# A change to a kernel

A Trainium2 kernel in raw Bass. Each change is traced through the code before it is run; then its result is given, and at the end why.

## The inputs

From the reference program:

~~~python
D_MODEL = 1024
BATCH = 1
SEQ = 256
DEPTH = 1
CHUNK = 64
MEM_LEN = 256
FOX_HEADS = 8
FOX_HEAD_DIM = 64
FOX_WIDTH = FOX_HEADS * FOX_HEAD_DIM
POOL_WIDTH = D_MODEL - FOX_WIDTH
POOL_WINDOWS = (2, 4, 8, 16)
POOL_GROUPS = len(POOL_WINDOWS)
POOL_GROUP_DIM = POOL_WIDTH // POOL_GROUPS
IN_COLS = 3 * FOX_WIDTH + POOL_WIDTH + FOX_HEADS
MEM_HEADS = 4
MEM_HEAD_DIM = 128
MEM_WIDTH = MEM_HEADS * MEM_HEAD_DIM
D_FF = ((-(-8 * D_MODEL // 3) + 255) // 256) * 256
Q_BLOCK = 128
EPS = 1e-6
DEPTH_2 = 2
N_A_LAYERS = DEPTH_2 // 2
N_B_LAYERS = DEPTH_2 - N_A_LAYERS
HEAD_DIM = 64
N_HEADS = D_MODEL // (2 * HEAD_DIM)
D_FF_2 = 2816
CONV_WIDTH = 3
NORM_EPS = 1e-6
_drawn_inputs = setup_inputs
def setup_inputs(seed=0):
    out = dict(first_inputs(seed))
    for name, value in second_inputs(seed + 1).items():
        if name != "x":
            out[name + "_2"] = value
    return out
def setup_inputs(seed=0):
    import zlib
    import numpy as np
    out = dict(_drawn_inputs(seed))
    spreads = {}
    factors = {'g_q_fox': 3.135,
     'g_k_fox': 3.151,
     'g_mem_q': 6.713,
     'g_mem_kv': 4.337,
     'g_q_mem': 6.553,
     'g_k_mem': 6.325,
     'g_ffn': 5.26,
     'kv_norm_g_2': 28.392,
     'attn_subln_g_2': 39.512,
     'norm_g_2': 6.601,
     'attn_lambda_2': 8.0}
    for name, (base, spread) in spreads.items():
        noise = np.random.default_rng([zlib.crc32(name.encode()), seed]).standard_normal(out[name].shape)
        drawn = base * np.exp(spread * noise) if base else spread * noise
        out[name] = __import__('jax').numpy.asarray(drawn.astype(out[name].dtype))
    for name, factor in factors.items():
        out[name] = (out[name] * factor).astype(out[name].dtype)
    return out
~~~

## The kernel

This version passes the check below. Parts that the changes do not touch are left out, as marked.

~~~python
import math
from contextlib import ExitStack
import numpy as np
import concourse.bass as bass
from concourse import mybir
F32 = mybir.dt.float32
F32R = mybir.dt.float32r
ALU = mybir.AluOpType
ACT = mybir.ActivationFunctionType
AX = mybir.AxisListType
P = 128
S = 256
TOKS = S // P
D = 1024
KD = D // P
HALF = 512
FOX_H, FOX_DH = 8, 64
MEM_H, MEM_DH = 4, 128
DIFF_H, DIFF_DH = 8, 64
# ... lines 20 to 24 left out
RING = 3
UNIT = 2048
U_MEMKV, U_IN, U_OUT, U_MQ, U_MO = 0, 4, 12, 16, 18
U_FFN = (20, 53, 102, 143, 184)
U_CIN, U_COUT, U_KV, U_Q, U_O = 86, 98, 135, 176, 180
# ... lines 30 to 43 left out
ST = {n: i for i, n in enumerate(["mem", "h0", "h1", "h2", "h3", "y0", "h4", "y1", "h5", "y2", "h6", "y3",
# ... lines 45 to 56 left out
def build(nc, a, out):
    lambda_init = 0.8 - 0.6 * math.exp(-0.3)
    SUB_M = 1.0 / (1.0 - lambda_init) ** 2
    slopes = [2.0 ** (-8.0 * (h + 1) / DIFF_H) for h in range(DIFF_H)]
    ctx = ExitStack()
    with ctx:
        def sb(name, shape, dt=F32):
            return ctx.enter_context(nc.sbuf_tensor(name, shape, dt))
        def sem(name):
            return ctx.enter_context(nc.semaphore(name))
# ... lines 67 to 69 left out
        xhi = sb("xt_hi", [P, KD, S], F32R)
        xlo = sb("xt_lo", [P, KD, S], F32R)
        h = sb("h", [P, TOKS, D])
        nat = sb("nat", [P, TOKS, D])
        Z = sb("Z", [P, TOKS, 4 * HALF])
        QT = sb("QT", [P, 8, S])
        KT = sb("KT", [P, 8, S])
# ... lines 77 to 79 left out
        ahi = sb("act_hi", [P, 2 * S], F32R)
        alo = sb("act_lo", [P, 2 * S], F32R)
# ... lines 82 to 86 left out
        tmp = sb("tmp", [P, TOKS, HALF])
        gpost = sb("gpost", [P, 2, D])
        gains = sb("gains", [P, 176])
        grow1 = sb("grow1", [P, P])
        grow2 = sb("grow2", [P, P])
        ident = sb("ident", [P, P])
# ... lines 93 to 99 stand in the diff
        wfhi = sb("wf_hi", [P, KD, FOX_H], F32R)
        wflo = sb("wf_lo", [P, KD, FOX_H], F32R)
        bf = sb("b_forget", [P, FOX_H])
        lamp = sb("lamp", [P, 4, DIFF_DH])
# ... lines 104 to 106 left out
        RS = sb("row_rstd", [P, len(ST), TOKS])
        HS = sb("head_squares", [P, 5, 16])
        HV = sb("head_var", [P, 5, 16])
        HR = sb("head_rstd", [P, 5, 16])
# ... lines 111 to 117 stand in the diff
        linv = sb("exp_inv", [P, 32])
        scores = [work[:, 384 * i:384 * i + 384] for i in range(4)]
        probs = [work[:, 1536 + 384 * i:1920 + 384 * i] for i in range(4)]
# ... lines 121 to 137 left out
        B = [ctx.enter_context(nc.psum_tensor(f"B{i}", [P, HALF], F32)) for i in range(6)]
        T = [ctx.enter_context(nc.psum_tensor(f"T{i}", [P, HALF], F32)) for i in range(2)]
        PAIR = [(B[0], B[1]), (B[2], B[3]), (B[4], B[5])]
        TURN = [T[0], T[1], B[4], B[5]]
        GU = PAIR[2]
        w_loaded = [sem(f"w_loaded{s}") for s in range(RING)]
        w_hi, w_lo, w_used = sem("w_hi_written"), sem("w_lo_written"), sem("w_unit_used")
        in_mem = [sem(f"mem_tok{t}_in") for t in range(TOKS)]
        in_x, in_id, in_small, in_const = sem("x_in"), sem("ident_in"), sem("small_in"), sem("const_in")
        in_gain, in_mgain = sem("gain_rows_in"), sem("memory_gain_row_in")
        gain_T, gain_ok = sem("gains_turned"), sem("gains_ready")
        post_in = [sem(f"post_gain{i}_in") for i in range(2)]
        t_done, xt_hi, xt_lo = sem("chunk_turned"), sem("xt_hi_written"), sem("xt_lo_written")
        ssq, rstd = sem("row_squares_summed"), sem("row_rstd_ready")
        h_up = sem("h_part_updated")
        tok0_done = sem("sum_tok0_half_done")
        mq_tok0 = sem("memory_queries_tok0_done")
        ev_a, ev_d = sem("group_evacuated_tok0"), sem("group_evacuated_tok1")
# ... lines 156 to 163 stand in the diff
                                                    sem("exp_done"), sem("probs_turned"), sem("probs_T_out"),
# ... lines 165 to 170 stand in the diff
                                                  sem("act_hi_written"), sem("act_lo_written"))
        conv_p, conv_t, conv_u, conv_c, conv_x = (sem("conv_product_ready"), sem("conv_turned"), sem("conv_u_out"),
                                                  sem("conv_taps_summed"), sem("conv_x_ready"))
        dve_step, act_step, pool_step = sem("dve_step"), sem("act_step"), sem("pool_step")
# ... lines 175 to 181 stand in the diff
        HN_D = 5
        @block.sync
        def _(sp):
            def load(u, slot, parts):
                if not (isinstance(u, int) and u < RING):
                    sp.wait_ge(w_lo, u - RING + 1)
                for dst, src in parts:
                    sp.dma_start(dst, src).then_inc(w_loaded[slot], 16)
            def k_unit(u, w, k0, col):
                v = w.rearrange("(k p) f -> p k f", p=P)
                r = raw[u % RING][:, :].rearrange("p (k c) -> p k c", k=4)
                load(u, u % RING, [(r[:, i:i + 2, :], v[:, k0 + i:k0 + i + 2, col:col + HALF]) for i in (0, 2)])
# ... lines 194 to 240 left out
        def _(pool):
# ... lines 242 to 253 left out
                for c in range(2):
                    pool.dma_start(grow2[r:r + 1, 64 * c:64 * c + 64], a[n]).then_inc(in_gain, 16)
            pool.dma_start(grow2[47:48, :], a["g_q_mem"]).then_inc(in_gain, 16)
# ... lines 257 to 262 stand in the diff
            with nc.allow_non_contiguous_dma(reason="8 columns of w_in"):
                pool.dma_start(wf[:, :, :], a["w_in"][0].rearrange("(k p) f -> p k f", p=P)[:, :, 2048:2056])\
                    .then_inc(in_small, 16)
            pool.dma_start(bf[:, :], a["b_forget"][0].partition_broadcast(P)).then_inc(in_small, 16)
            pool.dma_start(wpool[:, :, :], a["w_pool"][0].rearrange("g c d -> c g d")).then_inc(in_small, 16)
            pool.dma_start(lamp[:, :, :], a["attn_lambda_2"][0].partition_broadcast(P)).then_inc(in_small, 16)
            for dst, name in ((tri, "c_tri"), (foxmask, "c_mask"), (dist, "c_dist"), (sel, "c_sel"), (cnt16, "c_cnt")):
                full = (slice(None),) * len(dst.shape)
                pool.dma_start(dst[full], a[name][full]).then_inc(in_const, 16)
# ... lines 272 to 276 left out
            def windows():
                pool.wait_ge(pt_out, 2)
                pool.wait_ge(in_const, 80)
                for g, w in enumerate(WINDOWS):
                    if g == 0:
                        pool.wait_ge(pads_ok, 3)
                    src = poolT[:, g, :]
                    for level in range(g + 1):
                        d = 1 << level
                        dst = win[level % 2]
                        link(pool.tensor_tensor(dst[:, PAD:PAD + S], src[:, PAD:PAD + S], src[:, PAD - d:PAD + S - d],
                                                ALU.add))
                        src = dst
# ... lines 290 to 294 left out
            def rsqrt(dst, var, src, scale, eps, done):
                link(pool.tensor_scalar(var, src, scale, eps, ALU.mult, ALU.add))
                pool.tensor_tensor(dst, var, mhalf[:, 0:dst.shape[1]], ALU.pow).then_inc(done, 1)
            def row_stat(name, m=1.0):
                s = ST[name]
                for t in range(TOKS):
                    pool.wait_ge(ssq, 4 * s + 2 * t + 2)
                    v = SV[:, s, t:t + 1]
                    link(pool.tensor_tensor(v, SS[:, s, t, 0:1], SS[:, s, t, 1:2], ALU.add))
                    rsqrt(RS[:, s, t:t + 1], v, v, m / D, m * EPS, rstd)
            def head_stat(n, count, dh, m=1.0):
                pool.wait_ge(hn_sum, n + 1)
# ... lines 307 to 312 stand in the diff
            head_stat(1, TOKS * FOX_H, FOX_DH)
            head_stat(2, TOKS * FOX_H, FOX_DH)
            windows()
            row_stat("h1")
            for t in range(TOKS):
# ... lines 318 to 321 left out
                pool.tensor_tensor(HR[:, 3, c], HV[:, 3, c], RS[:, ST["h1"], t:t + 1].to_broadcast([P, MEM_H]),
                                   ALU.mult).then_inc(hn_r, 1)
# ... lines 324 to 327 left out
            for n, g in enumerate((2, 4)):
                pool.wait_ge(ev_a, EV_CIN + g + 1)
                pool.wait_ge(ev_d, EV_CIN + g + 1)
                pool.tensor_tensor(conv_places[g - 1], conv_places[g - 1], conv_places[g], ALU.mult).then_inc(conv_p, 1)
            row_stat("y1")
            post_gain(2, 0, 5)
# ... lines 334 to 340 stand in the diff
            for g in range(2):
                c = slice(8 * g, 8 * g + 8)
                l0 = lsum[:, 16 * g:16 * g + 16].rearrange("p (h c t) -> p c t h", c=2, t=2)[:, 0]
                pool.wait_ge(at_e, D_E + 16 * (g + 1))
                e = epsl[:, c].rearrange("p (t h) -> p t h", t=2)
                link(pool.tensor_tensor(e, l0, l0, ALU.mult))
                pool.tensor_scalar(epsl[:, c], epsl[:, c], SUB_M * EPS, 0.0, ALU.mult, ALU.add).then_inc(eps_l, 1)
# ... lines 348 to 357 left out
        def _(act):
# ... lines 359 to 367 left out
            def split_at(*units):
                for u in units:
                    if u < UNITS:
                        split(u, u % RING, u // RING)
            def turned_hi(name, gain_cols, t, k0=0, k1=KD):
                for k in range(k0, min(k1, CHUNKS[name])):
# ... lines 374 to 376 left out
                    act.activation(xhi[:, k, t * P:t * P + P], TURN[k // 2][:, (k % 2) * P:(k % 2) * P + P], ACT.Copy,
                                   scale=gains[:, g:g + 1]).then_inc(xt_hi, 1)
# ... lines 379 to 401 left out
            def evac(e, u_last, dst, pair, stat):
                act.wait_ge(w_used, u_last + 1)
                act.wait_ge(rstd, 2 * ST[stat] + 1)
                act.activation(dst, pair[0][:, :], ACT.Copy, scale=RS[:, ST[stat], 0:1]).then_inc(ev_a, 1)
            def head_square(n, src, e):
                act.wait_ge(ev_a, e + 1)
                act.wait_ge(ev_d, e + 1)
# ... lines 409 to 418 stand in the diff
            act.wait_ge(gain_ok, 2)
            turned_hi("mem", lambda k: G_MEMKV + k, 0)
            split_at(1)
            tok_squares("mem", lambda t, half: nat[:, t, half * HALF:half * HALF + HALF], 0, [(in_mem[0], 16)] * 2)
            turned_hi("mem", lambda k: G_MEMKV + k, 1)
            split_at(2)
            tok_squares("mem", lambda t, half: nat[:, t, half * HALF:half * HALF + HALF], 1, [(in_mem[1], 16)] * 2)
            split_at(3, 4)
            evac(EV_MEMKV, 1, nat[:, 0, 0:HALF], PAIR[0], "mem")
# ... lines 428 to 441 stand in the diff
            split_at(8, 9)
            evac(EV_IN + 1, 7, Z[:, 0, 512:1024], PAIR[1], "h0")
            head_square(2, Z[:, :, 512:1024], EV_IN + 1)
            act.wait_ge(f_out, 3)
            act.activation(fl[:, 2, :], fl[:, 1, :], ACT.Exp, scale=-1.0).then_inc(f_act, 1)
            act.wait_ge(f_act, 1)
            act.activation(fl[:, 3, :], fl[:, 2, :], ACT.Ln, bias=1.0).then_inc(f_act, 1)
            act.wait_ge(lam_ok, 2)
            act.activation(lam4[:, 2:4], lam4[:, 0:2], ACT.Exp).then_inc(lam_ok, 1)
            split_at(10)
            heads_out(HT_KM, memKT[:, 0:2, :], G_KM)
            split_at(11)
            evac(EV_IN + 2, 9, Z[:, 0, 1024:1536], PAIR[2], "h0")
# ... lines 455 to 460 stand in the diff
            act.wait_ge(pads_ok, 3)
            act.activation(poolT[:, 0:2, PAD:PAD + S], T[0][:, :].rearrange("p (c t) -> p c t", c=2), ACT.Copy)\
                .then_inc(pt_out, 1)
            def probs_out(r0, i, cols):
                act.wait_ge(at_r, r0 + i + 1)
# ... lines 466 to 482 stand in the diff
            for t in range(TOKS):
                act.activation(nat[:, t, HALF:D], B[t][:, :], ACT.Copy).then_inc(py_out, 1)
# ... lines 485 to 489 left out
            for t in range(TOKS):
                act.wait_ge(*((w_used, U_MQ + 2) if t else (mq_tok0, 1)))
                act.wait_ge(rstd, 2 * ST["h1"] + t + 1)
                act.wait_ge(hn_sum, 3)
                act.activation(SQ[:, t * HALF:t * HALF + HALF], PAIR[0][t][:, :], ACT.Square,
                               scale=RS[:, ST["h1"], t:t + 1]).then_inc(hn_sq, 1)
# ... lines 496 to 498 left out
            for i in range(MEM_H + 1):
                if i < MEM_H:
                    act.wait_ge(at_x, M_X + i + 1)
                    for t in range(TOKS):
                        col = 2 * i + t
# ... lines 504 to 511 left out
            def ffn(f, stat, reader, gain, squares=True):
# ... lines 513 to 515 left out
                def gate_of(j, u, pair):
# ... lines 517 to 519 left out
                    for t in range(TOKS):
                        act.activation(gate[:, t, :], pair[t][:, 0:256], ACT.Silu,
                                       scale=RS[:, ST[stat], t:t + 1]).then_inc(gate_ok, 1)
# ... lines 523 to 546 left out
            def conv_u_out(p):
# ... lines 548 to 554 left out
                for k in (2 * p, 2 * p + 1):
                    ins = act.activation(convx[:, k, :], u[:, k % 2, :], ACT.Copy,
                                         scale=gains[:, G_CONV + 16 + k:G_CONV + 17 + k])
# ... lines 558 to 594 left out
            sum_squares("y3", "q", U_FFN[3] + 32)
            turned("q", lambda k: n2(1, 2) + k, U_Q, lambda t: h_squares("h7", "q", t))
            split_at(U_Q + 3)
            evac(EV_Q, U_Q + 1, Z[:, 0, 0:HALF], PAIR[0], "h7")
# ... lines 599 to 606 stand in the diff
            for i in range(DIFF_H + 1):
                if i < DIFF_H:
# ... lines 609 to 615 stand in the diff
                    o_squares(0, 0)
                    o_squares(0, 1)
# ... lines 618 to 628 left out
        def _(dve):
# ... lines 630 to 638 left out
            def split_at(*units):
                for u in units:
                    if u < UNITS:
                        split(u, u % RING)
# ... lines 643 to 662 left out
            def evac(e, u_last, dst, pair, stat):
                dve.wait_ge(w_used, u_last + 1)
                dve.wait_ge(rstd, 2 * ST[stat] + 2)
                dve.tensor_scalar(dst, pair[1][:, :], RS[:, ST[stat], 1:2], None, ALU.mult).then_inc(ev_d, 1)
# ... lines 667 to 670 left out
            def head_scale(n, x, heads, dh):
                dve.wait_ge(hn_r, n + 1)
                v = x.rearrange("p t (h d) -> p t h d", d=dh)
                for t in range(TOKS):
                    r = HR[:, n, t * heads:(t + 1) * heads].unsqueeze(2).to_broadcast([P, heads, dh])
                    dve.tensor_tensor(v[:, t], v[:, t], r, ALU.mult).then_inc(hn_x, 1)
# ... lines 677 to 686 stand in the diff
                    dve.wait_ge(*((w_used, u_last + 1) if t else (tok0_done, 2 * H_UP[reader] + half + 1)))
                    part = h[:, t, half * HALF:half * HALF + HALF]
                    dve.tensor_tensor(part, part, PAIR[half][t][:, :], ALU.add).then_inc(h_up, 1)
            def post_update(b, stat, reader, t):
# ... lines 691 to 694 left out
                for half in range(2):
                    c = slice(half * HALF, half * HALF + HALF)
                    dve.wait_ge(ssq, 4 * ST[stat] + 2 * t + half + 1)
# ... lines 698 to 709 left out
            dve.tensor_copy(gains[:, G_MEMKV:G_MEMKV + 8], T[0][:, 0:8]).then_inc(gain_ok, 1)
# ... lines 711 to 716 left out
            dve.tensor_copy(gains[:, 0:G_ROWS1], T[0][:, 0:G_ROWS1]).then_inc(gain_ok, 1)
            dve.tensor_copy(gains[:, G_ROWS1 + 8:G_ROWS1 + G_ROWS2], T[0][:, 136:128 + G_ROWS2]).then_inc(gain_ok, 1)
            dve.wait_ge(gain_ok, 4)
            for g, dh in ((G_QF, FOX_DH), (G_QM, MEM_DH)):
                dve.tensor_scalar(gains[:, g:g + 1], gains[:, g:g + 1], dh ** -0.5, None, ALU.mult).then_inc(gain_ok, 1)
            dve.wait_ge(gain_ok, 6)
# ... lines 723 to 754 stand in the diff
            split_at(10)
            heads_out(HT_KM, memKT[:, 2:4, :], G_KM)
            split_at(11)
            evac(EV_IN + 2, 9, Z[:, 1, 1024:1536], PAIR[2], "h0")
            heads_out(HT_QF, QT[:, 2:4, :], G_QF)
            split_at(12)
# ... lines 761 to 775 stand in the diff
            for i in range(FOX_H):
                dve.wait_ge(at_s, i + 1)
                if i >= 4:
                    dve.wait_ge(at_e, 2 * (i - 3))
                for t, c0, c1 in ((0, 0, 128), (1, 128, 384)):
                    dve.scalar_tensor_tensor(out=scores[i % 4][:, c0:c1], in0=B[i % 4][:, c0:c1],
# ... lines 782 to 788 stand in the diff
                dve.wait_ge(at_v, v0 + heads)
                r = linv[:, 0:count].rearrange("p (h t) -> p t h", t=2)
                for t in range(TOKS):
                    dve.tensor_tensor(nat[:, t, 0:HALF].rearrange("p (h d) -> p h d", d=dh),
                                      B[4 + t][:, :].rearrange("p (h d) -> p h d", d=dh),
                                      r[:, t].unsqueeze(2).to_broadcast([P, heads, dh]), ALU.mult).then_inc(at_o, 1)
# ... lines 795 to 906 left out
            for g in range(4):
# ... lines 908 to 912 left out
                evac(EV_KV + g, U_KV + 2 * g + 1, kv_places[g][:, 1, :], PAIR[KV_PAIR[g]], "h6")
            ffn(3, "h6", "ffn3", n2(1, 0))
            turned("q", lambda k: n2(1, 2) + k, U_Q, lambda t: post_update(3, "y3", "q", t))
            split_at(U_Q + 3)
# ... lines 917 to 924 stand in the diff
                dve.wait_ge(at_e, D_E + 4 * i + 4)
                link(dve.reciprocal(linv[:, l1], lsum[:, l1]))
                link(dve.scalar_tensor_tensor(out=linv[:, l0], in0=lsum[:, l0], scalar=lam4[:, 0:1], in1=linv[:, l1],
                                              op0=ALU.mult, op1=ALU.mult))
                for t, c0, c1 in ((0, 0, 128), (1, 128, 384)):
                    dve.scalar_tensor_tensor(out=p0[:, c0:c1], in0=p1[:, c0:c1],
                                             scalar=linv[:, 4 * i + t:4 * i + t + 1], in1=p0[:, c0:c1],
                                             op0=ALU.mult, op1=ALU.add).then_inc(at_a, 1)
            def o_sum(g, t):
# ... lines 934 to 938 left out
                dve.scalar_tensor_tensor(out=HV[:, 4, c], in0=HS[:, 4, c], scalar=SUB_M / (2 * DIFF_DH),
                                         in1=epsl[:, c], op0=ALU.mult, op1=ALU.add).then_inc(hn_sum, 1)
            def o_norm(g, t):
                c = slice(8 * g + 4 * t, 8 * g + 4 * t + 4)
                dve.wait_ge(hn_r, HN_D + 2 * g + t + 1)
# ... lines 944 to 964 stand in the diff
                if i == 6:
                    o_norm(0, 0)
# ... lines 967 to 980 left out
        def _(pe):
# ... lines 982 to 989 left out
            def product(bank, s, c, k, t, first, last):
                x = slice(t * P, t * P + P)
                pe.matmul(bank[:, :], xlo[:, k, x], whi[s][:, c], start=first, stop=False)
                pe.matmul(bank[:, :], xhi[:, k, x], wlo[s][:, c], start=False, stop=False)
                return pe.matmul(bank[:, :], xhi[:, k, x], whi[s][:, c], start=False, stop=last)
            def columns(k):
                return slice(k % 4 * HALF, k % 4 * HALF + HALF)
            def k_unit(u, banks, k0):
                pe.wait_ge(w_lo, u + 1)
                for k in range(k0, k0 + 4):
                    for t in range(TOKS):
                        ins = product(banks[t], u % RING, columns(k), k, t, k == 0, k == KD - 1)
                ins.then_inc(w_used, 1)
            def group(u, banks):
                k_unit(u, banks, 0)
                k_unit(u + 1, banks, 4)
            def first_group(u, name, banks, src, waits, halves=False, tok0=None):
                for j in range(2 if halves else 4):
                    turn(name, 0, j, src, waits)
                for t in range(TOKS):
                    for k in range(KD):
# ... lines 1011 to 1021 left out
                        if t == 0 and k in (5, 7):
                            turn(name, 1, k - 5, src, waits)
                            turn(name, 1, k - 4, src, waits)
            def last_group(u, banks):
                for t in range(TOKS):
                    for k in range(KD):
                        if t == 0 and k % 4 == 0:
                            pe.wait_ge(w_lo, u + k // 4 + 1)
                        ins = product(banks[t], (u + k // 4) % RING, columns(k), k, t, k == 0, k == KD - 1)
                        if t and k % 4 == 3:
                            ins.then_inc(w_used, 1)
                        if t == 0 and k in (0, KD - 1):
                            ins.then_inc(tok0_done, 1)
            def h_waits(reader):
                return lambda t, half: [(h_up, h_ready(reader, t, half))]
# ... lines 1037 to 1049 stand in the diff
                pe.wait_ge(ht_d, n + 1)
            pe.wait_ge(in_id, 16)
            pe.wait_ge(in_mgain, 16)
            pe.transpose(T[0][:, 0:8], grow2[0:8, :], ident[0:8, 0:8]).then_inc(gain_T, 1)
# ... lines 1054 to 1058 left out
            pe.transpose(T[0][:, 128:128 + G_ROWS2], grow2[0:G_ROWS2, :], ident[0:G_ROWS2, 0:G_ROWS2])\
                .then_inc(gain_T, 1)
            k_unit(U_MEMKV + 3, PAIR[1], 4)
# ... lines 1062 to 1078 stand in the diff
            heads_turn(HT_KM, nat)
            k_unit(U_IN + 5, PAIR[2], 4)
            t_free_heads(HT_KM)
            pe.wait_ge(hn_x, 4)
            heads_turn(HT_QF, Z[:, :, 0:512])
            evacuated(EV_IN)
            k_unit(U_IN + 6, PAIR[0], 0)
# ... lines 1086 to 1100 stand in the diff
            evacuated(EV_IN + 2)
            for b in range(2):
                for c in range(2):
                    for t in range(TOKS):
                        col = 1024 + (2 * b + c) * P
# ... lines 1106 to 1116 left out
            def fox_scores(i):
                c, r = i // 2, slice(64 * (i % 2), 64 * (i % 2) + 64)
                if i >= 4:
                    pe.wait_ge(at_m, 2 * (i - 3))
# ... lines 1121 to 1133 stand in the diff
            fox_scores(2)
            for i in range(FOX_H):
                pe.wait_ge(at_e, 2 * i + 2)
# ... lines 1137 to 1202 left out
            def ffn(f, reader, waits):
# ... lines 1204 to 1211 left out
                def down(slot, t, half, first=False, last=False):
                    hi, lo = (last_hi, last_lo) if last else (ahi, alo)
# ... lines 1214 to 1264 left out
            def conv_feed(p, is_b):
                if not is_b:
                    pe.wait_ge(conv_p, p // 2 + 1)
                    src = Z[:, :, 512:1024] if p < 2 else Z[:, :, 1536:2048]
                    if p >= 2:
                        pe.wait_ge(conv_x, p - 1)
                else:
                    evacuated(EV_CIN + (0 if p < 2 else 5))
                    src = Z[:, :, 0:512] if p < 2 else nat[:, :, 512:1024]
# ... lines 1274 to 1320 left out
            heads_turn(HT_KD + 1, Z[:, :, 512:1024])
            k_unit(U_KV + 7, PAIR[KV_PAIR[3]], 4)
            t_free_heads(HT_KD + 1)
# ... lines 1324 to 1362 stand in the diff
            first_group(U_O, "ao", PAIR[0], nat, lambda t, half: [(at_o, 4 + 2 * (half + 1) if half == 0 else 7 + t)],
                        halves=True)
# ... lines 1365 to 1370 left out
def constants():
    p, t = np.arange(P), np.arange(S)
    ones = np.float32(1.0)
    tri = np.stack([(j * P + p[:, None] <= t[None, :]) for j in range(TOKS)], axis=1).astype(np.float32)
# ... lines 1375 to 1383 stand in the diff
        "c_tri": tri,
        "c_mask": np.where(gap >= 0, 0.0, NEG).astype(np.float32),
        "c_dist": np.where(gap >= 0, -gap, NEG).astype(np.float32),
# ... lines 1387 to 1402 left out
~~~

## The check

Each version is built for the chip and then run in the instruction-level simulator with its race detector on. The run must end, and the outputs must be finite and agree with the reference within bounds. A version can fail by a data race, a semaphore race, a deadlock, NaN or inf, wrong values, a read of memory that it has not written, or a refusal by the build. The simulator fills memory that was never written with NaN and refuses most reads of bytes that still belong to an earlier tile.

## Change 1, to the kernel above

~~~diff
--- before.py
+++ after.py
@@ -93,7 +93,11 @@
         tri = sb("tri", [P, TOKS, S])
         foxmask = sb("foxmask", [P, 384])
         dist = sb("dist", [P, 384])
-        sel = tmp[0:FOX_H, :, :].rearrange("p t (h c) -> p (t h) c", c=P)
+        distr = sb("dist_rounded", [P, 384], F32R)
+        CK = 32 + FOX_H
+        sel = tmp[0:CK, :, :].rearrange("p t (h c) -> p (t h) c", c=P)
+        selr = [t[0:CK, :].rearrange("p (h c) -> p h c", c=P) for t in (ahi, alo)]
+        slopeI = [t[:, :].rearrange("p (h c) -> p h c", c=P) for t in (ahi, alo)]
         cnt16 = sb("cnt16", [P, 4, 16])
         wpool = sb("wpool", [P, 4, P])
         wf = sb("wf", [P, KD, FOX_H])
@@ -111,7 +115,9 @@
         mhalf = sb("minus_half", [P, 16])
         fl = sb("forget", [P, 4, 16])
         cn = sb("cum_nat", [P, TOKS, FOX_H])
-        cT = sb("cum_T", [FOX_H, S])
+        fT = sb("forget_T", [FOX_H, S])
+        logf = sb("log_f", [P, TOKS, CK])
+        cT = sb("cum_T", [CK, S], F32R)
         nmax = sb("neg_max", [P, 32])
         lsum = sb("exp_sum", [P, 32])
         epsl = sb("eps_sum2", [P, 16])
@@ -156,8 +162,9 @@
         hn_sq, hn_sum, hn_r, hn_x = sem("head_squared"), sem("head_summed"), sem("head_rstd"), sem("head_normed")
         ht, ht_a, ht_d = sem("heads_turned"), sem("heads_T_bank0_out"), sem("heads_T_bank1_out")
         wf_hi_s, wf_lo_s = sem("wf_hi_written"), sem("wf_lo_written")
-        f_done, f_out, f_act, f_log = sem("f_product"), sem("f_logit_out"), sem("f_exp_ln"), sem("f_log_ready")
-        c_done, c_out = sem("cumsum_done"), sem("cumsum_out")
+        f_done, f_raw, f_out, f_act, f_log = sem("f_product"), sem("f_product_out"), sem("f_logit_out"), sem("f_exp_ln"), sem("f_log_ready")
+        c_done, c_out, c_hi = sem("cumsum_done"), sem("cumsum_out"), sem("cumsum_hi_written")
+        logf_0, sel_ok = sem("log_f_zeroed"), sem("selectors_ready")
         pt_done, pt_out = sem("pool_turned"), sem("pool_T_out")
         mixed_ok, py_done, py_out = sem("pool_mixed"), sem("pool_product"), sem("pool_out")
         at_s, at_m, at_x, at_e, at_r, at_c, at_v = (sem("scores_done"), sem("scores_masked"), sem("row_max_ready"),
@@ -165,6 +172,7 @@
                                                     sem("values_done"))
         at_o, at_a = sem("attention_out"), sem("diff_probs_ready")
         pads_ok = sem("pool_pads_zero")
+        alibi_ok = sem("alibi_ready")
         eps_l = sem("eps_sum2_ready")
         lam_ok = sem("lambda_ready")
         gate_ok, act_ok, act_t, act_hi, act_lo = (sem("gate_ready"), sem("act_ready"), sem("act_turned"),
@@ -175,7 +183,7 @@
         out_done = sem("out_written")
         block = ctx.enter_context(nc.Block())
         M_S, M_X, M_E, M_R = FOX_H, 2 * FOX_H, 2 * FOX_H, FOX_H
-        D_S, D_M, D_X, D_E, D_R = M_S + MEM_H, 2 * FOX_H, M_X + MEM_H, M_E + 2 * MEM_H, M_R + MEM_H
+        D_S, D_X, D_E, D_R = M_S + MEM_H, M_X + MEM_H, M_E + 2 * MEM_H, M_R + MEM_H
         HT_KM, HT_QF, HT_KF, HT_QM, HT_KD, HT_QD = 0, 1, 2, 3, 4, 6
         FEED_U, FEED_B = (1, 2, 5, 6), (3, 4, 7, 8)
         EV_MEMKV, EV_IN, EV_CIN, EV_KV, EV_Q = 0, 2, 6, 12, 16
@@ -257,6 +265,7 @@
             pool.dma_start(grow2[48:49, :], a["g_k_mem"]).then_inc(in_gain, 16)
             pool.dma_start(grow1[0:96, :], a["norm_g_2"].rearrange("l i (k c) -> (l i k) c", c=P)).then_inc(in_gain, 16)
             pool.dma_start(grow1[96:120, :], a["conv_k_2"].rearrange("l w (k c) -> (l w k) c", c=P)).then_inc(in_gain, 16)
+            pool.memset(logf[:, :, :], 0.0).then_inc(logf_0, 1)
             pool.memset(mhalf[:, :], -0.5).then_inc(pool_step, 1)
             steps[0] += 1
             pool.wait_ge(pool_step, steps[0])
@@ -307,6 +316,9 @@
                 rsqrt(HR[:, n, 0:count], HV[:, n, 0:count], HS[:, n, 0:count], m / dh, m * EPS, hn_r)
             post_gain(0, 0, 1)
             post_gain(1, 0, 3)
+            pool.wait_ge(in_const, 80)
+            for g in range(2):
+                pool.tensor_copy(selr[g], sel[:, 4 * g:4 * g + 4, :]).then_inc(sel_ok, 1)
             row_stat("mem")
             head_stat(0, TOKS * MEM_H, MEM_DH)
             row_stat("h0")
@@ -334,7 +346,12 @@
             row_stat("h5")
             row_stat("y2", 4.0)
             post_gain(3, 1, 1)
+            pool.tensor_copy(distr[:, :], dist[:, :]).then_inc(alibi_ok, 1)
             row_stat("h6")
+            pool.wait_ge(w_used, U_FFN[3] + 32)
+            for i in range(DIFF_H):
+                pool.tensor_scalar(slopeI[i // 4][:, i % 4, :], ident[:, :], slopes[i], 0.0, ALU.mult, ALU.add)\
+                    .then_inc(alibi_ok, 1)
             row_stat("y3", 4.0)
             post_gain(4, 1, 3)
             row_stat("h7")
@@ -409,10 +426,10 @@
                 if n:
                     act.wait_ge(hn_sum, n)
                 act.activation(SQ[:, :].rearrange("p (t c) -> p t c", t=2), src, ACT.Square).then_inc(hn_sq, 1)
-            def heads_out(n, dst, gain_col=None, scale=1.0):
+            def heads_out(n, dst, gain_col=None, scale=1.0, bank=T[0]):
                 act.wait_ge(ht, 2 * n + 1)
                 g = scale if gain_col is None else gains[:, gain_col:gain_col + 1]
-                act.activation(dst, T[0][:, :].rearrange("p (c t) -> p c t", c=2), ACT.Copy, scale=g)\
+                act.activation(dst, bank[:, :].rearrange("p (c t) -> p c t", c=2), ACT.Copy, scale=g)\
                     .then_inc(ht_a, 1)
             split_at(0)
             act.dma_start(h[:, :, :], a["x"][0].rearrange("(t p) d -> p t d", p=P)).then_inc(in_x, 16)
@@ -428,14 +445,16 @@
             head_square(0, nat[:, :, 0:HALF], EV_MEMKV)
             split_at(5)
             act.wait_ge(gain_ok, 6)
+            act.wait_ge(in_small, 64)
+            act.activation(wfhi[:, :, :], wf[:, :, :], ACT.Copy).then_inc(wf_hi_s, 1)
             turned_hi("x", lambda k: G_MIX + k, 0)
             h_squares("h0", "x", 0)
             evac(EV_MEMKV + 1, 3, memV[:, 0, :], PAIR[1], "mem")
             turned_hi("x", lambda k: G_MIX + k, 1)
             split_at(6)
             h_squares("h0", "x", 1)
-            act.wait_ge(in_small, 64)
-            act.activation(wfhi[:, :, :], wf[:, :, :], ACT.Copy).then_inc(wf_hi_s, 1)
+            act.wait_ge(f_done, 1)
+            act.activation(fT[:, :], T[0][0:FOX_H, 0:S], ACT.Copy).then_inc(f_raw, 1)
             split_at(7)
             evac(EV_IN, 5, Z[:, 0, 0:512], PAIR[0], "h0")
             head_square(1, Z[:, :, 0:512], EV_IN)
@@ -455,6 +474,8 @@
             heads_out(HT_QF, QT[:, 0:2, :], G_QF)
             split_at(12)
             heads_out(HT_KF, KT[:, 0:2, :], G_KF)
+            act.wait_ge(c_done, 1)
+            act.activation(cT[:, :], B[3][0:CK, 0:S], ACT.Copy).then_inc(c_hi, 1)
             split_at(13)
             evac(EV_IN + 3, 11, Z[:, 0, 1536:2048], PAIR[0], "h0")
             act.wait_ge(pt_done, 1)
@@ -466,17 +487,17 @@
                 if i >= 2:
                     act.wait_ge(at_v, r0 + i - 1)
                 act.activation(pT[i % 2][:, 0:cols], T[i % 2][:, 0:cols], ACT.Copy).then_inc(at_c, 1)
-            def causal_exp(x0, col0, i):
+            def causal_exp(x0, i, src):
                 act.wait_ge(at_x, x0 + 2 * i + 2)
                 for t, c0, c1 in ((0, 0, 128), (1, 128, 384)):
-                    col = col0 + 2 * i + t
-                    act.activation(probs[i % 4][:, c0:c1], scores[i % 4][:, c0:c1], ACT.Exp,
+                    col = 2 * i + t
+                    act.activation(probs[i % 4][:, c0:c1], src[:, c0:c1], ACT.Exp,
                                    bias=nmax[:, col:col + 1], accum_out=lsum[:, col:col + 1]).then_inc(at_e, 1)
             for i in range(FOX_H + 1):
                 if i < FOX_H:
                     if i >= 4:
                         act.wait_ge(at_r, i - 3)
-                    causal_exp(0, 0, i)
+                    causal_exp(0, i, scores[i % 4])
                 if i:
                     probs_out(0, i - 1, 384)
             act.wait_ge(py_done, 1)
@@ -599,8 +620,6 @@
             split_at(U_Q + 4)
             heads_out(HT_QD, QT[:, 0:2, :], scale=DIFF_DH ** -0.5)
             split_at(U_Q + 5)
-            evac(EV_Q + 1, U_Q + 3, Z[:, 0, HALF:D], PAIR[1], "h7")
-            heads_out(HT_QD + 1, QT[:, 4:6, :], scale=DIFF_DH ** -0.5)
             def o_squares(g, t):
                 act.wait_ge(at_v, D_R + 4 * g + 4)
                 act.activation(osq[:, t, g * HALF:g * HALF + HALF], PAIR[g][t][:, :], ACT.Square).then_inc(hn_sq, 1)
@@ -609,7 +628,11 @@
                     for m in (2 * i, 2 * i + 1):
                         if m >= 4:
                             act.wait_ge(at_r, D_R + i - 1)
-                        causal_exp(D_X, 0, m)
+                        causal_exp(D_X, m, B[4 + m % 2])
+                if i == 2:
+                    evac(EV_Q + 1, U_Q + 3, Z[:, 0, HALF:D], PAIR[1], "h7")
+                if i == 3:
+                    heads_out(HT_QD + 1, QT[:, 4:6, :], scale=DIFF_DH ** -0.5, bank=B[2])
                 if i:
                     probs_out(D_R, i - 1, 384)
                 if i == 5:
@@ -677,10 +700,10 @@
             def head_norm(n, x, heads, dh):
                 head_sum(n, heads, dh)
                 head_scale(n, x, heads, dh)
-            def heads_out(n, dst, gain_col=None, scale=1.0):
+            def heads_out(n, dst, gain_col=None, scale=1.0, bank=T[1]):
                 dve.wait_ge(ht, 2 * n + 2)
                 g = scale if gain_col is None else gains[:, gain_col:gain_col + 1]
-                dve.tensor_scalar(dst, T[1][:, :].rearrange("p (c t) -> p c t", c=2), g, None, ALU.mult)\
+                dve.tensor_scalar(dst, bank[:, :].rearrange("p (c t) -> p c t", c=2), g, None, ALU.mult)\
                     .then_inc(ht_d, 1)
             def h_update(reader, u_last, t):
                 for half in range(2):
@@ -723,32 +746,35 @@
             head_sum(0, MEM_H, MEM_DH)
             split_at(5)
             turned_lo("x", lambda k: G_MIX + k, 0)
+            dve.wait_ge(wf_hi_s, 1)
+            dve.tensor_tensor(wflo[:, :, :], wf[:, :, :], wfhi[:, :, :].bitcast(F32), ALU.subtract).then_inc(wf_lo_s, 1)
             head_scale(0, nat[:, :, 0:HALF], MEM_H, MEM_DH)
             evac(EV_MEMKV + 1, 3, memV[:, 1, :], PAIR[1], "mem")
             turned_lo("x", lambda k: G_MIX + k, 1)
             split_at(6)
-            dve.wait_ge(wf_hi_s, 1)
-            dve.tensor_tensor(wflo[:, :, :], wf[:, :, :], wfhi[:, :, :].bitcast(F32), ALU.subtract).then_inc(wf_lo_s, 1)
             for i in range(2):
                 link(dve.tensor_tensor(work[:, 64 * i:64 * i + DIFF_DH], lamp[:, 2 * i, :], lamp[:, 2 * i + 1, :], ALU.mult))
                 dve.reduce_sum(lam4[:, i:i + 1], work[:, 64 * i:64 * i + DIFF_DH], AX.X).then_inc(lam_ok, 1)
             split_at(7)
             evac(EV_IN, 5, Z[:, 1, 0:512], PAIR[0], "h0")
             head_norm(1, Z[:, :, 0:512], FOX_H, FOX_DH)
+            dve.wait_ge(f_done, 2)
+            f2 = fl[:, 0, :].rearrange("p (t c) -> p t c", t=2)
+            for t in range(TOKS):
+                dve.scalar_tensor_tensor(out=f2[:, t, :], in0=T[1][:, 8 * t:8 * t + 8], scalar=RS[:, ST["h0"], t:t + 1],
+                                         in1=bf[:, :], op0=ALU.mult, op1=ALU.add).then_inc(f_out, 1)
             split_at(8, 9)
             evac(EV_IN + 1, 7, Z[:, 1, 512:1024], PAIR[1], "h0")
             head_norm(2, Z[:, :, 512:1024], FOX_H, FOX_DH)
-            dve.wait_ge(f_done, 1)
-            f2 = fl[:, 0, :].rearrange("p (t c) -> p t c", t=2)
-            for t in range(TOKS):
-                dve.scalar_tensor_tensor(out=f2[:, t, :], in0=T[0][:, 8 * t:8 * t + 8], scalar=RS[:, ST["h0"], t:t + 1],
-                                         in1=bf[:, :], op0=ALU.mult, op1=ALU.add).then_inc(f_out, 1)
             dve.wait_ge(f_out, 2)
             dve.scalar_tensor_tensor(out=fl[:, 1, :], in0=fl[:, 0, :], scalar=-1.0, in1=fl[:, 0, :], op0=ALU.mult,
                                      op1=ALU.max).then_inc(f_out, 1)
             dve.wait_ge(f_act, 2)
-            dve.scalar_tensor_tensor(out=fl[:, 0, :], in0=fl[:, 0, :], scalar=0.0, in1=fl[:, 3, :], op0=ALU.min,
-                                     op1=ALU.subtract).then_inc(f_log, 1)
+            dve.wait_ge(logf_0, 1)
+            for c in (0, 32):
+                dve.scalar_tensor_tensor(out=logf[:, :, c:c + FOX_H], in0=f2, scalar=0.0,
+                                         in1=fl[:, 3, :].rearrange("p (t c) -> p t c", t=2), op0=ALU.min,
+                                         op1=ALU.subtract).then_inc(f_log, 1)
             dve.wait_ge(lam_ok, 3)
             dve.scalar_tensor_tensor(out=lam4[:, 0:1], in0=lam4[:, 3:4], scalar=-lambda_init, in1=lam4[:, 2:3],
                                      op0=ALU.add, op1=ALU.subtract).then_inc(lam_ok, 1)
@@ -761,15 +787,17 @@
             heads_out(HT_KF, KT[:, 2:4, :], G_KF)
             dve.wait_ge(c_done, 1)
             dve.tensor_copy(cn[:, :, :], B[2][:, 0:16].rearrange("p (t c) -> p t c", t=2)).then_inc(c_out, 1)
-            dve.tensor_copy(cT[:, :], B[3][0:FOX_H, 0:S]).then_inc(c_out, 1)
+            dve.wait_ge(c_hi, 1)
+            low = slice(32, CK)
+            dve.tensor_tensor(cT[low, :], B[3][low, 0:S], cT[low, :].bitcast(F32), ALU.subtract).then_inc(c_out, 1)
             split_at(13)
             evac(EV_IN + 3, 11, Z[:, 1, 1536:2048], PAIR[0], "h0")
             dve.wait_ge(pt_done, 2)
             dve.tensor_copy(poolT[:, 2:4, PAD:PAD + S], T[1][:, :].rearrange("p (c t) -> p c t", c=2)).then_inc(pt_out, 1)
-            def row_max(i, col0):
+            def row_max(i, src):
                 for t, c0, c1 in ((0, 0, 128), (1, 128, 384)):
-                    col = col0 + 2 * i + t
-                    dve.tensor_reduce(nmax[:, col:col + 1], scores[i % 4][:, c0:c1], AX.X, ALU.max, negate=True)\
+                    col = 2 * i + t
+                    dve.tensor_reduce(nmax[:, col:col + 1], src[:, c0:c1], AX.X, ALU.max, negate=True)\
                         .then_inc(at_x, 1)
             dve.wait_ge(in_const, 80)
             dve.wait_ge(c_out, 2)
@@ -782,7 +810,7 @@
                                              scalar=cn[:, t, i:i + 1], in1=foxmask[:, c0:c1], op0=ALU.add,
                                              op1=ALU.add).then_inc(at_m, 1)
                 dve.wait_ge(at_m, 2 * i + 2)
-                row_max(i, 0)
+                row_max(i, scores[i % 4])
             def values_out(e0, count, v0, heads, dh):
                 dve.wait_ge(at_e, e0 + count)
                 link(dve.reciprocal(linv[:, 0:count], lsum[:, 0:count]))
@@ -917,8 +945,6 @@
             evac(EV_Q, U_Q + 1, Z[:, 1, 0:HALF], PAIR[0], "h7")
             split_at(U_Q + 4)
             heads_out(HT_QD, QT[:, 2:4, :], scale=DIFF_DH ** -0.5)
-            split_at(U_Q + 5)
-            evac(EV_Q + 1, U_Q + 3, Z[:, 1, HALF:D], PAIR[1], "h7")
             def combine(i):
                 p0, p1 = probs[2 * i % 4], probs[(2 * i + 1) % 4]
                 l0, l1 = slice(4 * i, 4 * i + 2), slice(4 * i + 2, 4 * i + 4)
@@ -944,21 +970,21 @@
                 r = HR[:, 4, c].unsqueeze(2).to_broadcast([P, 4, 128])
                 dve.tensor_tensor(nat[:, t, g * HALF:g * HALF + HALF].rearrange("p (h d) -> p h d", d=128),
                                   PAIR[g][t][:, :].rearrange("p (h d) -> p h d", d=128), r, ALU.mult).then_inc(at_o, 1)
-            for i in range(DIFF_H + 1):
-                if i < DIFF_H:
-                    for m in (2 * i, 2 * i + 1):
-                        dve.wait_ge(at_s, D_S + m + 1)
-                        if m >= 4:
-                            dve.wait_ge(at_e, D_E + 2 * (m - 3))
-                        dve.scalar_tensor_tensor(out=scores[m % 4], in0=dist[:, :], scalar=slopes[i],
-                                                 in1=B[4 + m % 2][:, 0:384], op0=ALU.mult, op1=ALU.add)\
-                            .then_inc(at_m, 1)
-                        dve.wait_ge(at_m, D_M + m + 1)
-                        row_max(m, 0)
-                        if m == 1:
-                            heads_out(HT_QD + 1, QT[:, 6:8, :], scale=DIFF_DH ** -0.5)
-                if i:
-                    combine(i - 1)
+            def diff_max(m):
+                if m < 2 * DIFF_H:
+                    dve.wait_ge(at_s, D_S + m + 1)
+                    row_max(m, B[4 + m % 2])
+            diff_max(0)
+            diff_max(1)
+            split_at(U_Q + 5)
+            for i in range(DIFF_H):
+                diff_max(2 * i + 2)
+                combine(i)
+                diff_max(2 * i + 3)
+                if i == 1:
+                    evac(EV_Q + 1, U_Q + 3, Z[:, 1, HALF:D], PAIR[1], "h7")
+                if i == 2:
+                    heads_out(HT_QD + 1, QT[:, 6:8, :], scale=DIFF_DH ** -0.5, bank=B[3])
                 if i == 5:
                     o_sum(0, 0)
                     o_sum(0, 1)
@@ -1037,13 +1063,13 @@
             def evacuated(e):
                 pe.wait_ge(ev_a, e + 1)
                 pe.wait_ge(ev_d, e + 1)
-            def heads_turn(n, src):
+            def heads_turn(n, src, banks=T):
                 for b in range(2):
                     for c in range(2):
                         for t in range(TOKS):
                             col = (2 * b + c) * P
-                            ins = pe.transpose(T[b][:, (2 * c + t) * P:(2 * c + t) * P + P], src[:, t, col:col + P],
-                                               ident[:, :])
+                            ins = pe.transpose(banks[b][:, (2 * c + t) * P:(2 * c + t) * P + P],
+                                               src[:, t, col:col + P], ident[:, :])
                     ins.then_inc(ht, 1)
             def t_free_heads(n):
                 pe.wait_ge(ht_a, n + 1)
@@ -1062,17 +1088,20 @@
             pe.wait_ge(gain_ok, 4)
             evacuated(EV_MEMKV)
             first_group(U_IN, "x", PAIR[0], h, lambda t, half: [(in_x, 16)])
+            pe.wait_ge(wf_lo_s, 1)
+            f = T[0][0:FOX_H, 0:S]
+            for k in range(KD):
+                pe.matmul(f, wfhi[:, k, :], xlo[:, k, :], start=k == 0, stop=False)
+                pe.matmul(f, wflo[:, k, :], xhi[:, k, :], start=False, stop=False)
+                ins = pe.matmul(f, wfhi[:, k, :], xhi[:, k, :], start=False, stop=k == KD - 1)
+            ins.then_inc(f_done, 1)
             evacuated(EV_MEMKV + 1)
-            group(U_IN + 2, PAIR[1])
-            pe.wait_ge(wf_lo_s, 1)
+            k_unit(U_IN + 2, PAIR[1], 0)
+            pe.wait_ge(f_raw, 1)
             for t in range(TOKS):
-                x = slice(t * P, t * P + P)
-                for k in range(KD):
-                    o = T[0][:, 8 * t:8 * t + 8]
-                    pe.matmul(o, xlo[:, k, x], wfhi[:, k, :], start=k == 0, stop=False)
-                    pe.matmul(o, xhi[:, k, x], wflo[:, k, :], start=False, stop=False)
-                    ins = pe.matmul(o, xhi[:, k, x], wfhi[:, k, :], start=False, stop=k == KD - 1)
+                ins = pe.transpose(T[1][:, 8 * t:8 * t + 8], fT[:, t * P:t * P + P], ident[0:FOX_H, 0:FOX_H])
             ins.then_inc(f_done, 1)
+            k_unit(U_IN + 3, PAIR[1], 4)
             k_unit(U_IN + 4, PAIR[2], 0)
             pe.wait_ge(f_out, 2)
             pe.wait_ge(hn_x, 2)
@@ -1086,15 +1115,15 @@
             t_free_heads(HT_QF)
             pe.wait_ge(hn_x, 6)
             heads_turn(HT_KF, Z[:, :, 512:1024])
-            pe.wait_ge(f_log, 1)
+            pe.wait_ge(f_log, 2)
             pe.wait_ge(in_const, 80)
             evacuated(EV_IN + 1)
             for t in range(TOKS):
                 for j in range(t + 1):
-                    pe.matmul(B[2][:, 8 * t:8 * t + 8], tri[:, j, t * P:t * P + P], fl[:, 0, 8 * j:8 * j + 8],
+                    pe.matmul(B[2][:, 8 * t:8 * t + 8], tri[:, j, t * P:t * P + P], logf[:, j, 0:FOX_H],
                               start=j == 0, stop=j == t)
             for j in range(TOKS):
-                ins = pe.matmul(B[3][0:FOX_H, 0:S], fl[:, 0, 8 * j:8 * j + 8], tri[:, j, :], start=j == 0, stop=j == 1)
+                ins = pe.matmul(B[3][0:CK, 0:S], logf[:, j, :], tri[:, j, :], start=j == 0, stop=j == 1)
             ins.then_inc(c_done, 1)
             k_unit(U_IN + 7, PAIR[0], 4)
             t_free_heads(HT_KF)
@@ -1121,13 +1150,14 @@
                 b = B[i % 4]
                 for q, lo, width in ((0, 0, P), (1, P, S)):
                     pe.matmul(b[:, lo:lo + width], QT[r, c, q * P:q * P + P], KT[r, c, 0:width], start=True, stop=False)
-                    ins = pe.matmul(b[:, lo:lo + width], sel[:, i, :], cT[:, 0:width], start=False, stop=True)
+                    ins = pe.matmul(b[:, lo:lo + width], selr[i // 4][:, i % 4, :], cT[:, 0:width], start=False, stop=True)
                 ins.then_inc(at_s, 1)
             def fox_values(i):
                 pe.wait_ge(at_c, i + 1)
                 d = slice(64 * i, 64 * i + 64)
                 causal_values(i, B[4][:, d], B[5][:, d], Z[:, :, 1536 + 64 * i:1600 + 64 * i])
             pe.wait_ge(c_out, 2)
+            pe.wait_ge(sel_ok, 2)
             evacuated(EV_IN + 3)
             fox_scores(0)
             fox_scores(1)
@@ -1324,39 +1354,53 @@
             evacuated(EV_KV + 2)
             ffn(3, "ffn3", lambda t, half: [])
             first_group(U_Q, "q", PAIR[0], h, h_waits("q"))
-            k_unit(U_Q + 2, PAIR[1], 0)
-            evacuated(EV_Q)
-            heads_turn(HT_QD, Z[:, :, 0:512])
-            k_unit(U_Q + 3, PAIR[1], 4)
+            def q_chunks(*ks):
+                for k in ks:
+                    if k % 4 == 0:
+                        pe.wait_ge(w_lo, U_Q + 2 + k // 4 + 1)
+                    for t in range(TOKS):
+                        ins = product(PAIR[1][t], (U_Q + 2 + k // 4) % RING, columns(k), k, t, k == 0, k == KD - 1)
+                    if k % 4 == 3:
+                        ins.then_inc(w_used, 1)
             def diff_scores(m):
+                if m >= 2 * DIFF_H:
+                    return
                 c, r = m // 2, slice(64 * (m % 2), 64 * (m % 2) + 64)
-                if m == 0:
-                    t_free_heads(HT_QD)
                 if m >= 2:
-                    pe.wait_ge(at_m, D_M + m - 1)
+                    pe.wait_ge(at_e, D_E + 2 * m - 2)
                 b = B[4 + m % 2]
-                pe.matmul(b[:, 0:P], QT[r, c, 0:P], KT[r, c, 0:P], start=True, stop=True)
-                pe.matmul(b[:, P:3 * P], QT[r, c, P:2 * P], KT[r, c, 0:S], start=True, stop=True).then_inc(at_s, 1)
+                pe.matmul(b[:, 0:3 * P], slopeI[c // 4][:, c % 4, :], distr[:, :], start=True, stop=False)
+                pe.matmul(b[:, 0:P], QT[r, c, 0:P], KT[r, c, 0:P], start=False, stop=True)
+                pe.matmul(b[:, P:3 * P], QT[r, c, P:2 * P], KT[r, c, 0:S], start=False, stop=True).then_inc(at_s, 1)
             def diff_values(i):
                 pe.wait_ge(at_c, D_R + i + 1)
                 d = slice((i % 4) * P, (i % 4) * P + P)
                 causal_values(i, PAIR[i // 4][0][:, d], PAIR[i // 4][1][:, d], VD[:, :, i * P:i * P + P])
+            q_chunks(0, 1)
+            evacuated(EV_Q)
+            heads_turn(HT_QD, Z[:, :, 0:512])
+            q_chunks(2, 3)
+            t_free_heads(HT_QD)
+            pe.wait_ge(alibi_ok, DIFF_H + 1)
             diff_scores(0)
             diff_scores(1)
-            diff_scores(2)
-            evacuated(EV_Q + 1)
-            heads_turn(HT_QD + 1, Z[:, :, 512:1024])
-            diff_scores(3)
-            t_free_heads(HT_QD + 1)
+            q_chunks(4)
             for i in range(DIFF_H):
-                if i + 2 < DIFF_H:
-                    diff_scores(2 * i + 4)
+                if i == 3:
+                    t_free_heads(HT_QD + 1)
+                diff_scores(2 * i + 2)
+                diff_scores(2 * i + 3)
+                if i == 0:
+                    q_chunks(5, 6)
+                if i == 1:
+                    q_chunks(7)
                 pe.wait_ge(at_a, 2 * i + 2)
                 if i >= 2:
                     pe.wait_ge(at_c, D_R + i - 1)
                 causal_turn(i, probs[2 * i % 4], at_r)
-                if i + 2 < DIFF_H:
-                    diff_scores(2 * i + 5)
+                if i == 2:
+                    evacuated(EV_Q + 1)
+                    heads_turn(HT_QD + 1, Z[:, :, 512:1024], PAIR[1])
                 if i:
                     diff_values(i - 1)
             diff_values(DIFF_H - 1)
@@ -1375,9 +1419,9 @@
     q = np.concatenate([np.zeros(P), np.full(S, P)])
     k = np.concatenate([np.arange(P), np.arange(S)])
     gap = (q[None, :] + p[:, None] - k[None, :]).astype(np.float32)
-    sel = np.zeros((FOX_H, FOX_H, P), np.float32)
+    sel = np.zeros((32 + FOX_H, FOX_H, P), np.float32)
     for i in range(FOX_H):
-        sel[i, i, :] = -ones
+        sel[i, i, :] = sel[32 + i, i, :] = -ones
     cnt = np.stack([1.0 / np.minimum(np.arange(16) + 1, w) for w in WINDOWS]).astype(np.float32)
     return {
         "c_ident": np.eye(P, dtype=np.float32),
~~~

### Trace

1. Hunks in order.
 - Buffers: new `distr` (F32R), 40-row views `sel` and `selr`, and a 128-row view `slopeI`, the last two over `ahi`/`alo`. `cT` grows to 40 rows of F32R; `fT` and `logf` are added.
 - Semaphores: `f_raw`, `c_hi`, `logf_0`, `sel_ok` and `alibi_ok` are new; `D_M` goes.
 - Pool: zeroes `logf`, copies `sel` into `ahi`/`alo`, later writes `distr` and eight scaled identities.
 - Act: takes a `bank` argument, moves `wfhi` earlier, adds the `fT` and `cT` copies, and exps diff scores from PSUM. `evac(EV_Q + 1)` and the second QD turn move into the loop.
 - DVE: forget logits come from T[1], two `logf` writes, a low-part `cT`, `row_max` from PSUM, a new diff loop.
 - PE: f is computed as [8, 256] in T[0] and turned to T[1]; cumsum has 40 rows; selectors are F32R; alibi is a matmul; `q_chunks` is interleaved.
 - Constants: `sel` gets rows 32 + i.

2. Space: `distr` 1536, `fT` 1024 and `logf` 320 add 2880 bytes per partition. The total cannot be formed because allocations are left out.

3. Selectors. `tmp` rows hold 2 × 512 = 8 × 128, so `sel` is [40, 8, 128] and matches the constant. Pool waits `in_const` 80 and copies heads 0–3 into `ahi` and 4–7 into `alo`, incrementing `sel_ok` to 2; PE waits 2 before `fox_scores(0)`. Could FFN writes to `ahi` overtake the fox reads? The activations they split are turned by PE after the fox scores, and the Trainium skill's TensorE page says matmuls start and complete in program order. This closes on the transposes; the split lines themselves are left out.

4. Forget product. Act now waits `in_small` 64 and writes `wfhi` before the x turns. The four small DMAs are issued early on the pool queue, so no cycle arises. DVE waits `wf_hi_s`, which also covers `bf` and `lamp`. PE waits `wf_lo_s` and writes T[0][0:8, 0:256]: stationary [128, 8], moving [128, 256], shapes agree. T[0]'s x chunks were consumed to form `xlo`, which the same products need.
 Act copies T[0] after `f_done` 1; PE waits `f_raw` 1 and transposes 8 × 128 slices into T[1][:, 0:16], raising `f_done` to 2. DVE reads T[1] after 2. `heads_turn(HT_KM, nat)` follows `f_out` 2, so T[0] and T[1] are both free.

5. Could this cycle? PE needs `w_lo` 7 for unit 6; Act and DVE both split 6 before their f waits. PE needs `w_lo` 8 for unit 7 after its transposes; Act splits 7 after `fT`, DVE after `lam4`, neither needing more PE work than the f product. DVE's `head_norm(1)` rests on Act's `head_square(1)`, needing EV_IN and `hn_sum` 1. Act's `f_out` 3 wait follows `head_square(2)`, and DVE posts the third after `head_norm(2)`. No cycle.

6. `logf`: the memset posts `logf_0`; DVE waits it and writes columns 0:8 and 32:40, `f_log` 2, which PE awaits. Columns 8:32 are zero, so B[3] rows 8–31 are written zeros, not stale bytes. Act copies B[3][0:40] into `cT`, posts `c_hi`; DVE then rewrites rows 32:40 as PSUM minus rounded value. Rows i and 32 + i have selector −1, so hi + lo is subtracted. DVE reads B[2] while Act reads B[3]: different banks. Both DVE inputs of the subtract start at partition 32, only one in PSUM. `c_out` still ends at 2. Values are right.

7. Alibi writes: `distr` after `in_const`. Then Pool waits `w_used` 143 + 32 = 175, units 0–174. Is `ahi` still read by unit 175? The printed line is `hi, lo = (last_hi, last_lo) if last else (ahi, alo)`, so the last down uses other buffers. Unit order inside `ffn` is left out; the units number 33 = 3 × 11, and the last index 175 fits the last down. `alibi_ok` reaches 1 + 8 = 9 = `DIFF_H + 1`, which PE awaits. `ident` reaches Pool through PE's `in_id` wait and `w_used`.

8. Diff PSUM group: start=True over columns 0:384, then start=False over 0:128 and 128:384. On the chip the bank's bits are set by the first and the others add, as the Trainium skill's PSUM page describes. The matrix is slope × identity, so row p gives slope × `dist`[p]; integer distances and powers of two are exact. `NEG` is left out; zero times a finite value gives zero.

9. Score banks. `diff_scores(2)` writes B4 after `at_e` D_E + 2, both exps of m = 0; those follow `at_x` D_X + 2, both maxima. For m = 15 the wait is D_E + 28, m = 13's exps. So DVE, Act and PE never share B4 or B5. The dropped `at_m` gate is covered by `at_e`. `scores` is no longer used here; `probs` reuse waits `at_r` D_R + i − 1, the turn of the pair two back, itself behind `combine`.

10. Deferred Q half. `q_chunks` covers k = 0–7, incrementing at 3 and 7; unit 179 completes in PE trip 1, `w_used` 180. DVE evacuates at i = 1 after `diff_max(5)`; scores 5 are issued before that chunk 7. Act evacuates at i = 2 after exps 4 and 5; exp 4 needs `at_r` D_R + 1, PE trip 0. PE trip 2 awaits both, then turns into B2/B3. Act reads B2 at i = 3 after exps 6 and 7, DVE reads B3 at i = 2 after `diff_max(7)`; scores 6 and 7 precede the turn. PE trip 3 waits `t_free_heads`, then scores 8 use QT[:, 4]. `diff_values(4)` enters PAIR[1] in trip 5, after that.

11. Does the first split of `U_Q + 5` stall? It needs unit 178 used, which is `q_chunks(2, 3)`, before any score. Trip 0 of DVE: `diff_max(2)`, `combine(0)` at D_E + 4, `diff_max(3)`; PE reaches scores 3 before waiting `at_a` 2. Last trip: PE's 16 and 17 return, `diff_max(16)` returns, `combine(7)` at D_E + 32 gives `at_a` 16 of the loop.

12. `o_sum` at DVE i = 5 follows `diff_max(13)`; scores 13 need exp 11, which Act issues at i = 5 before `o_squares`. `o_squares` needs value 3, PE trip 4. No cycle. The DVE loop is now 8 trips; tail lines 967–980 are left out, and no printed line depends on trip 8.

13. The riskiest new access is Pool overwriting `ahi`/`alo` with identities; it is closed by the 175 wait with the `last_hi`/`last_lo` choice. The other doubts rest on unseen lines: SBUF total and `NEG`. The forecast is a pass.

Verdict before the run: it passes the check (chance of passing: 80 in 100).

### Result

The version failed with a data race.

~~~text
PsumBankConflict: PSUM bank conflict (core 0): PE WRITE(B1) and the earlier PE WRITE(B1) both use PSUM bank 1, partitions 0-31, and nothing orders them: the earlier instruction is PE instruction #391 and engine PE is only synchronized with PE instructions through #378. PSUM collision: two Tensor Engine matmuls from different row tiles (stationary operands at SBUF partitions 64 and 0, tiling mode 64x128) write the same PSUM bank quadrant (partitions 0-127 and 0-127) without ordering. The PE array runs different row tiles of one tiling mode concurrently; on trn2 this is NRT error 1004 (PSUM_COLLISION) at 4 or more fp32 columns per matmul and silently wrong sums at 1-2 columns.
Prior Instruction I-3980 :  PE Matmult out=[dt.float32@B1_set:[[512, 128], [1, 128]]] in=[dt.float32@KT_set+131072:[[2048, 64], [1, 128]], dt.float32@QT_set+131072:[[2048, 64], [1, 128]]] start_tensor_calc=True stop_tensor_calc=False tile_size=(64, 128) tile_position=(64, 0) 
Current Instruction I-3981 :  PE Matmult out=[dt.float32@B1_set:[[512, 128], [1, 128]]] in=[dt.float32r@cum_T_set:[[256, 40], [1, 128]], dt.float32r@act_hi_set+128:[[512, 40], [1, 128]]] start_tensor_calc=False stop_tensor_calc=True tile_size=(64, 128) tile_position=(0, 0) 
~~~

## Why change 1 failed

Another version passed the same check. Against the failing version (the hunks that bear on the fault; one other is left out):

~~~diff
--- before.py
+++ after.py
@@ -94,7 +94,7 @@
         foxmask = sb("foxmask", [P, 384])
         dist = sb("dist", [P, 384])
         distr = sb("dist_rounded", [P, 384], F32R)
-        CK = 32 + FOX_H
+        CK = 64 + FOX_H
         sel = tmp[0:CK, :, :].rearrange("p t (h c) -> p (t h) c", c=P)
         selr = [t[0:CK, :].rearrange("p (h c) -> p h c", c=P) for t in (ahi, alo)]
         slopeI = [t[:, :].rearrange("p (h c) -> p h c", c=P) for t in (ahi, alo)]
@@ -771,7 +771,7 @@
                                      op1=ALU.max).then_inc(f_out, 1)
             dve.wait_ge(f_act, 2)
             dve.wait_ge(logf_0, 1)
-            for c in (0, 32):
+            for c in (0, 64):
                 dve.scalar_tensor_tensor(out=logf[:, :, c:c + FOX_H], in0=f2, scalar=0.0,
                                          in1=fl[:, 3, :].rearrange("p (t c) -> p t c", t=2), op0=ALU.min,
                                          op1=ALU.subtract).then_inc(f_log, 1)
@@ -788,7 +788,7 @@
             dve.wait_ge(c_done, 1)
             dve.tensor_copy(cn[:, :, :], B[2][:, 0:16].rearrange("p (t c) -> p t c", t=2)).then_inc(c_out, 1)
             dve.wait_ge(c_hi, 1)
-            low = slice(32, CK)
+            low = slice(64, CK)
             dve.tensor_tensor(cT[low, :], B[3][low, 0:S], cT[low, :].bitcast(F32), ALU.subtract).then_inc(c_out, 1)
             split_at(13)
             evac(EV_IN + 3, 11, Z[:, 1, 1536:2048], PAIR[0], "h0")
@@ -1419,9 +1422,9 @@
     q = np.concatenate([np.zeros(P), np.full(S, P)])
     k = np.concatenate([np.arange(P), np.arange(S)])
     gap = (q[None, :] + p[:, None] - k[None, :]).astype(np.float32)
-    sel = np.zeros((32 + FOX_H, FOX_H, P), np.float32)
+    sel = np.zeros((64 + FOX_H, FOX_H, P), np.float32)
     for i in range(FOX_H):
-        sel[i, i, :] = sel[32 + i, i, :] = -ones
+        sel[i, i, :] = sel[64 + i, i, :] = -ones
     cnt = np.stack([1.0 / np.minimum(np.arange(16) + 1, w) for w in WINDOWS]).astype(np.float32)
     return {
         "c_ident": np.eye(P, dtype=np.float32),
~~~

The fault is inside one odd head of `fox_scores`. For i = 1, `r = slice(64 * (i % 2), 64 * (i % 2) + 64)` gives partitions 64 to 127, so the score matmul writes B1 from row tile (64, 0), size (64, 128). The next instruction accumulates `selr[i // 4][:, i % 4, :]` with `cT[:, 0:width]` into the same 128 columns.

With `CK = 32 + FOX_H` its contraction is 40 rows, which the message shows as tile (64, 128) at (0, 0). Two row tiles of one tiling mode therefore write one bank with nothing but queue order between them.

The message gives the rule, and the Trainium skill's PSUM page agrees: different row tiles must not write one bank at once, and hardware does not arbitrate.

The old 8-row `sel` and `cT` probably took a smaller tile, hence another mode; no run prints its tile.

The repair sets `CK = 64 + FOX_H`. Seventy-two rows exceed a 64-row tile, so the selector matmul likely spans all rows and no second row tile of that mode remains. The moved `logf`, `low` and `sel` rows keep the values consistent. That cures the pairing, rather than hiding it.

The kernel would fail on a chip too: the skill page measures error 1004 at four or more fp32 columns, and 128 are written.

The trace in hindsight. Step 6 examined the growth of `cT` for values, evacuation banks and start partitions, and step 3 examined who fills and who later overwrites `ahi` and `alo`. Neither set the 40-row operand beside its neighbour in the changed line `pe.matmul(b[:, lo:lo + width], selr[i // 4][:, i % 4, :], cT[:, 0:width], start=False, stop=True)`.

Step 3 also rested on "matmuls start and complete in program order" from the TensorE page. Its use there, for the reads of `ahi` and `alo`, holds; but the PSUM page excepts different row tiles writing one bank, and no step asked whether queue order protects two PE writes of one bank.

The printed code gave the row counts and starts: `r` covers 64 rows from 64 for odd i, and `CK` is 40 rows from 0, more than 32 and at most 64. The smallest tile that holds either is 64 rows, at different positions, as the message confirms.

Step 8 likewise checked accumulation bits and values in `diff_scores` but no row tiles, though its 128-row `slopeI` operand does not form this pair. Step 13 named the `ahi`/`alo` overwrite as the riskiest access, which was not the failing place. The recounted byte sums and semaphore values of the other steps hold.

To carry over. When a change alters the contraction rows of a matmul that accumulates into a bank, work out the tile size and row position of every matmul writing that bank. Two row positions of one tiling mode that write the same bank and quadrant need ordering beyond the PE queue.
